# Reordering the manually scheduled prologue of the Strassen-Winograd up-projection: operand sums, splits and first matmul groups

A Trainium2 kernel in Tile, reviewed for correctness before it was run.

## The reference

~~~python
import math
import jax, jax.numpy as jnp
from jax import lax
import numpy as np
D_MODEL = 1024
BATCH = 1
SEQ = 1024
DEPTH = 1
MIX_WIDTH = D_MODEL
ATTN_WIDTH = MIX_WIDTH // 2
POOL_WIDTH = MIX_WIDTH - ATTN_WIDTH
HEAD_DIM = 64
N_HEADS = ATTN_WIDTH // HEAD_DIM
POOL_WINDOWS = (2, 4, 8, 16)
N_POOL_GROUPS = len(POOL_WINDOWS)
POOL_GROUP = POOL_WIDTH // N_POOL_GROUPS
D_FF = 4 * D_MODEL
PLE_DIM = 256
Q_BLOCK = 128
LN_EPS = 1e-5
RMS_EPS = 1e-6
DN_ALPHA = float((2 * DEPTH) ** 0.25)
DN_BETA = float((8 * DEPTH) ** -0.25)
PROJ_WIDTH = 3 * ATTN_WIDTH + POOL_WIDTH
kernel_name = "hymba_stickbreak_pool_deepnorm"
def layer_norm(x, g, b):
    xf = x.astype(jnp.float32)
    mu = jnp.mean(xf, axis=-1, keepdims=True)
    var = jnp.mean(jnp.square(xf - mu), axis=-1, keepdims=True)
    y = (xf - mu) * lax.rsqrt(var + LN_EPS)
    return (y * g.astype(jnp.float32) + b.astype(jnp.float32)).astype(x.dtype)
def stick_breaking_attention(q, k, v):
    B, H, S, Dh = q.shape
    n_blk = S // Q_BLOCK
    scale = 1.0 / math.sqrt(Dh)
    q_blocks = q.reshape(B, H, n_blk, Q_BLOCK, Dh).transpose(2, 0, 1, 3, 4)
    starts = jnp.arange(n_blk, dtype=jnp.int32) * Q_BLOCK
    k_pos = jnp.arange(S, dtype=jnp.int32)
    kf = k.astype(jnp.float32)
    vf = v.astype(jnp.float32)
    def one_block(args):
        q_blk, start = args
        z = jnp.einsum("bhqd,bhkd->bhqk", q_blk.astype(jnp.float32), kf) * scale
        q_pos = start + jnp.arange(Q_BLOCK, dtype=jnp.int32)
        mask = k_pos[None, :] < q_pos[:, None]
        log_not = jnp.where(mask, jax.nn.log_sigmoid(-z), 0.0)
        suffix = lax.cumsum(log_not, axis=3, reverse=True) - log_not
        weights = jnp.where(mask, jnp.exp(jax.nn.log_sigmoid(z) + suffix), 0.0)
        return jnp.einsum("bhqk,bhkd->bhqd", weights, vf)
    out = lax.map(one_block, (q_blocks, starts))
    return out.transpose(1, 2, 0, 3, 4).reshape(B, H, S, Dh)
def multiscale_pool(u, w_pool, pool_scale):
    B, S, _ = u.shape
    uf = u.astype(jnp.float32)
    csum = jnp.cumsum(uf, axis=1)
    pos = jnp.arange(S, dtype=jnp.int32)
    diffs = []
    for g, w in enumerate(POOL_WINDOWS):
        sl = slice(g * POOL_GROUP, (g + 1) * POOL_GROUP)
        cg = csum[..., sl]
        lag = jnp.pad(cg, ((0, 0), (w, 0), (0, 0)))[:, :S]
        count = jnp.minimum(pos + 1, w).astype(jnp.float32)[None, :, None]
        diffs.append((cg - lag) / count - uf[..., sl])
    d = jnp.stack(diffs, axis=2)
    y = jnp.einsum("bsgc,gcd->bsgd", d, w_pool.astype(jnp.float32))
    return y.reshape(B, S, POOL_WIDTH) * pool_scale.astype(jnp.float32)
def setup_inputs(seed: int = 0) -> dict:
    key = jax.random.key(seed)
    ks = jax.random.split(key, 24)
    nrm = lambda k, shape, s: jax.random.normal(k, shape, jnp.float32) * s
    L = DEPTH
    x = jax.random.normal(ks[0], (BATCH, SEQ, D_MODEL), jnp.float32)
    p = jax.random.normal(ks[1], (L, BATCH, SEQ, PLE_DIM), jnp.float32)
    emb_ln_g = 1.0 + nrm(ks[2], (D_MODEL,), 0.02)
    emb_ln_b = nrm(ks[3], (D_MODEL,), 0.02)
    col_scale = jnp.concatenate([
        jnp.ones((2 * ATTN_WIDTH,), jnp.float32),
        jnp.full((ATTN_WIDTH + POOL_WIDTH,), DN_BETA, jnp.float32)])
    w_in = nrm(ks[4], (L, D_MODEL, PROJ_WIDTH), D_MODEL ** -0.5) * col_scale
    attn_out_g = 1.0 + nrm(ks[5], (L, ATTN_WIDTH), 0.02)
    w_pool = nrm(ks[6], (L, N_POOL_GROUPS, POOL_GROUP, POOL_GROUP), POOL_GROUP ** -0.5 * DN_BETA)
    pool_scale = 1.0 + nrm(ks[7], (L, POOL_WIDTH), 0.02)
    w_out = nrm(ks[8], (L, MIX_WIDTH, D_MODEL), MIX_WIDTH ** -0.5 * DN_BETA)
    ln1_g = 1.0 + nrm(ks[9], (L, D_MODEL), 0.02)
    ln1_b = nrm(ks[10], (L, D_MODEL), 0.02)
    w_up = nrm(ks[11], (L, D_MODEL, D_FF), D_MODEL ** -0.5 * DN_BETA)
    w_down = nrm(ks[12], (L, D_FF, D_MODEL), D_FF ** -0.5 * DN_BETA)
    ln2_g = 1.0 + nrm(ks[13], (L, D_MODEL), 0.02)
    ln2_b = nrm(ks[14], (L, D_MODEL), 0.02)
    w_ple = nrm(ks[15], (L, PLE_DIM, D_MODEL), PLE_DIM ** -0.5 * DN_BETA)
    w_ple_gate = nrm(ks[16], (L, D_MODEL, D_MODEL), D_MODEL ** -0.5)
    ln3_g = 1.0 + nrm(ks[17], (L, D_MODEL), 0.02)
    ln3_b = nrm(ks[18], (L, D_MODEL), 0.02)
    return {"x": x, "p": p, "emb_ln_g": emb_ln_g, "emb_ln_b": emb_ln_b,
            "w_in": w_in, "attn_out_g": attn_out_g, "w_pool": w_pool, "pool_scale": pool_scale,
            "w_out": w_out, "ln1_g": ln1_g, "ln1_b": ln1_b, "w_up": w_up, "w_down": w_down,
            "ln2_g": ln2_g, "ln2_b": ln2_b, "w_ple": w_ple, "w_ple_gate": w_ple_gate,
            "ln3_g": ln3_g, "ln3_b": ln3_b}
def reference(x, p, emb_ln_g, emb_ln_b, w_in, attn_out_g, w_pool, pool_scale, w_out,
              ln1_g, ln1_b, w_up, w_down, ln2_g, ln2_b, w_ple, w_ple_gate, ln3_g, ln3_b):
    B, S, D = x.shape
    dt = x.dtype
    x = layer_norm(x, emb_ln_g, emb_ln_b)
    for i in range(DEPTH):
        proj = x @ w_in[i]
        q, k, v, u = jnp.split(proj, [ATTN_WIDTH, 2 * ATTN_WIDTH, 3 * ATTN_WIDTH], axis=-1)
        to_heads = lambda t: t.reshape(B, S, N_HEADS, HEAD_DIM).transpose(0, 2, 1, 3)
        o = stick_breaking_attention(to_heads(q), to_heads(k), to_heads(v))
        o = o * lax.rsqrt(jnp.mean(o * o, axis=-1, keepdims=True) + RMS_EPS)
        o = o.transpose(0, 2, 1, 3).reshape(B, S, ATTN_WIDTH) * attn_out_g[i].astype(jnp.float32)
        pooled = multiscale_pool(u, w_pool[i], pool_scale[i])
        mixed = jnp.concatenate([o, pooled], axis=-1).astype(dt) @ w_out[i]
        x = layer_norm(DN_ALPHA * x + mixed, ln1_g[i], ln1_b[i])
        h = jnp.square(jax.nn.relu(x @ w_up[i])) @ w_down[i]
        x = layer_norm(DN_ALPHA * x + h, ln2_g[i], ln2_b[i])
        ple = (p[i] @ w_ple[i]) * jax.nn.sigmoid(x @ w_ple_gate[i])
        x = layer_norm(DN_ALPHA * x + ple, ln3_g[i], ln3_b[i])
    return x
_first_inputs = setup_inputs
def setup_inputs(seed=0):
    import zlib
    import numpy as np
    out = dict(_first_inputs(seed))
    spreads = {}
    factors = {'emb_ln_g': 2.774,
     'emb_ln_b': 2.792,
     'attn_out_g': 34.875,
     'pool_scale': 42.191,
     'ln1_g': 7.969,
     'ln1_b': 8.075,
     'ln2_g': 7.829,
     'ln2_b': 8.179,
     'ln3_g': 8.266,
     'ln3_b': 8.353}
    for name, (base, spread) in spreads.items():
        noise = np.random.default_rng([zlib.crc32(name.encode()), seed]).standard_normal(out[name].shape)
        drawn = base * np.exp(spread * noise) if base else spread * noise
        out[name] = __import__('jax').numpy.asarray(drawn.astype(out[name].dtype))
    for name, factor in factors.items():
        out[name] = (out[name] * factor).astype(out[name].dtype)
    return out
_narrow_inputs = setup_inputs
def setup_inputs(seed=0):
    out = dict(_narrow_inputs(seed))
    wider = {'attn_out_g': 4.06,
     'pool_scale': 4.07,
     'ln2_g': 3.09,
     'ln2_b': 3.1,
     'ln3_g': 3.24,
     'ln3_b': 3.23}
    for name, times in wider.items():
        mean = out[name].mean()
        out[name] = (mean + times * (out[name] - mean)).astype(out[name].dtype)
    return out
_drawn_inputs = setup_inputs
def setup_inputs(seed=0):
    import zlib
    import numpy as np
    out = dict(_drawn_inputs(seed))
    spreads = {}
    factors = {}
    for name, (base, spread) in spreads.items():
        noise = np.random.default_rng([zlib.crc32(name.encode()), seed]).standard_normal(out[name].shape)
        drawn = base * np.exp(spread * noise) if base else spread * noise
        out[name] = __import__('jax').numpy.asarray(drawn.astype(out[name].dtype))
    for name, factor in factors.items():
        out[name] = (out[name] * factor).astype(out[name].dtype)
    return out
~~~

## The kernel before

This version deadlocked:

~~~text
DeadlockException: Deadlock detected!
Tile hid3_4790 (needed by I-4791, InstTensorCopy from kernel.py::610) is waiting for a slot of tag 'ra' of pool 'sb' (bufs=6); all of that tag's slots are held by hid0_4658, hid0_4688, xval_4049, xval_4086, xval_4123, xval_4362.
Tile uraw_4847 (needed by I-4848, InstDMACopy from kernel.py::58) is waiting for a slot of tag 'DG' of pool 'sb' (bufs=1); all of that tag's slots are held by uraw_4446.
If the tiles on a line above must be live at the same time, raise bufs= for their tag or give some of them another tag.
  line 1081, in kernel: with _tile.TileContext(nc, schedule_with_timeline_sim=True) as tc:
~~~

Parts that the change does not touch are left out, as marked.

~~~python
from contextlib import ExitStack
import concourse.bass as bass
import concourse.tile as tile
from concourse import mybir
from concourse.masks import make_identity
from concourse._compat import with_exitstack
F32 = mybir.dt.float32
F32R = mybir.dt.float32r
AF = mybir.ActivationFunctionType
ALU = mybir.AluOpType
AX = mybir.AxisListType
PSUM = bass.MemoryType.PSUM
DRAM = bass.MemoryType.DRAM
P = 128
S = 1024
D = 1024
NT = S // P
NK = D // P
CH = 512
NH = 8
HD = 64
FF = 4096
NF = FF // P
WINDOWS = (2, 4, 8, 16)
PAD = 16
ALPHA = float(2 ** 0.25)
LN_EPS = 1e-5
RMS_EPS = 1e-6
@with_exitstack
def hymba_layer(ctx: ExitStack, tc: tile.TileContext, x, p, emb_g, emb_b, w_in, attn_g, w_pool,
# ... lines 31 to 33 left out
    V, A, G, T = nc.vector, nc.scalar, nc.gpsimd, nc.tensor
# ... lines 35 to 37 left out
    const = ctx.enter_context(tc.tile_pool(name="const", bufs=1))
    small = ctx.enter_context(tc.tile_pool(name="small", bufs=4))
    sb = ctx.enter_context(tc.tile_pool(name="sb", bufs=1))
    pspool = ctx.enter_context(tc.tile_pool(name="ps", bufs=1, space=PSUM))
    dram = ctx.enter_context(tc.tile_pool(name="dram", bufs=1, space=DRAM))
    BUFS = {"X": 8, "K": 14, "ra": 6, "at": 4, "VS": 3, "DG": 1, "wr": 2, "wt": 4}
    def slot(tag, name, dt=F32):
        return sb.tile([P, 1024], dt, name=name, tag=tag, bufs=BUFS[tag])
    def big(name):
        return sb.tile([P, 2048], F32R, name=name, tag="X", bufs=BUFS["X"])
    def bank(tag, name="bk"):
        return pspool.tile([P, CH], F32, name=name, tag=tag, bufs=2)
    def split(src, h, l, eng=None):
        A.copy(out=h, in_=src)
        (eng or V).tensor_tensor(out=l, in0=src, in1=h.bitcast(F32), op=ALU.subtract)
    def mm3(ps, lh, ll, rh, rl, start, stop, **kw):
        T.matmul(ps, lhsT=lh, rhs=rh, start=start, stop=False, **kw)
        T.matmul(ps, lhsT=lh, rhs=rl, start=False, stop=False, **kw)
        T.matmul(ps, lhsT=ll, rhs=rh, start=False, stop=stop, **kw)
    def load(dst, src):
        nc.sync.dma_start(out=dst, in_=src)
    def load_split(src, h, l, shape=None, eng=None, raw=None):
        raw = slot("wr", "wraw") if raw is None else raw
        load(raw.rearrange(*shape[:1], **shape[1]) if shape else raw, src)
        split(raw, h, l, eng)
    def load_rows(tag, vec, name):
        t = slot(tag, name)
        load(t, vec.unsqueeze(0).broadcast_to([P, D]))
        return t
    def col_block(w, c0):
        h, l = slot("wt", "wh", F32R), slot("wt", "wl", F32R)
        sh = ("p (k c) -> p k c", dict(c=P))
        load_split(w[:, c0:c0 + P].rearrange("(k p) c -> p k c", p=P), h, l, sh)
        return h.rearrange(sh[0], **sh[1]), l.rearrange(sh[0], **sh[1])
    def norm_stats(src, tag="", st=None):
        if st is None:
            st = small.tile([P, 2, 6], F32, name="st", tag="st" + tag)
            for n in range(2):
                V.bn_stats(out=st[:, n, :], in_=src[:, n * CH:(n + 1) * CH])
        mv = small.tile([P, 2], F32, name="mv", tag="mv" + tag)
        V.bn_aggr(out=mv, in_=st)
        var = small.tile([P, 1], F32, name="var", tag="var" + tag)
        V.tensor_scalar_add(out=var, in0=mv[:, 1:2], scalar1=LN_EPS)
        rs = small.tile([P, 1], F32, name="rs", tag="rs" + tag)
# ... lines 82 to 101 left out
    ident = const.tile([P, P], F32, name="ident")
    make_identity(nc, ident)
    mhalf = const.tile([P, 16], F32, name="mhalf")
    V.memset(mhalf, -0.5)
    rc = const.tile([P, 16], F32, name="rc")
    for i in range(16):
        V.memset(rc[:, i:i + 1], 1.0 / (i + 1))
    hm = const.tile([P, 2], F32, name="hm")
# ... lines 110 to 112 left out
    eps = const.tile([P, 1], F32, name="eps")
    V.memset(eps, RMS_EPS)
    osc = const.tile([P, NK], F32, name="osc")
    xspill = dram.tile([NT, P, D], F32, name="xspill")
# ... lines 117 to 124 left out
    vspill = dram.tile([NT, P, D], F32, name="vspill")
    mspill = dram.tile([NK, P, S], F32, name="mspill")
# ... lines 127 to 224 left out
    pspill = dram.tile([NT, P, D], F32, name="pspill")
# ... lines 226 to 237 left out
    def embed(i):
        ts = slice(i % 4 * P, (i % 4 + 1) * P)
        ph, pl = pt[i // 4]
        pe = slot("wt" if i < 4 else "VS", "pe")
        for c in range(2):
            cs = slice(c * CH, (c + 1) * CH)
# ... lines 244 to 297 left out
    RATES = (0.37, 0.6)
    AHEAD = 3
# ... lines 300 to 346 left out
    def gather(k):
# ... lines 348 to 354 left out
        ob = small.tile([HD, 2 * P], F32, name="ob", bufs=2)
# ... lines 356 to 363 left out
    def rms_stats(pr):
# ... lines 365 to 368 left out
        rs = small.tile([P, 2 * NT], F32, name="rms", bufs=2)
# ... lines 370 to 392 left out
    def pool_group(g, t):
        uh, ul = t["h"], t["l"]
        w = WINDOWS[g]
        wpr = small.tile([P, P], F32, name="wpr", bufs=1)
        load(wpr, w_pool[g])
        wph = small.tile([P, P], F32R, name="wph", bufs=1)
        wpl = small.tile([P, P], F32R, name="wpl", bufs=1)
# ... lines 400 to 416 left out
        e = small.tile([P, 16], F32, name="e", bufs=2)
# ... lines 418 to 462 left out
    NG = NF // 2
# ... lines 464 to 472 left out
    OPS = {"p1": ("a11", "b11"), "p2": ("a12", "b21"), "p3": ("s4", "b22"), "p4": ("a22", "t4"),
           "p5": ("s1", "t1"), "p6": ("s2", "t2"), "p7": ("s3", "t3")}
    L, R = slice(0, CH), slice(CH, S)
    def tt(eng, o, i0, i1, op=ALU.subtract):
        eng.tensor_tensor(out=o, in0=i0, in1=i1, op=op)
    xb = {}
    def x_pair(name):
# ... lines 480 to 492 left out
    def normed(i, tps):
# ... lines 494 to 496 left out
        if i < 4:
# ... lines 498 to 500 left out
            return
        x_sum("t1", t, tps)
        x_sum("t2", t, tps)
        if i < 6:
            x_split("b22", tps[1], ts)
    def x_sum(name, t, tps=None, eng=V):
        b11, b21, t1, t2 = [xval[i][:, cs] for i in (t, t + 4) for cs in (L, R)]
        v = lambda u: u.rearrange(tokens, t=P)
        if name == "t1":
            tt(V, v(t1), tps[0], v(b11))
        elif name == "t2":
            tt(V, v(t2), tps[1], v(t1))
        elif name == "t3":
            tt(eng, b11, t2, b11)
        else:
            tt(eng, b21, b21, t2)
    def x_part(name, t):
        if name not in xb:
            xb[name] = [big(name + w).rearrange(tokens, t=CH) for w in "hl"]
        b11, b21, t1, t2 = [xval[i][:, cs] for i in (t, t + 4) for cs in (L, R)]
        ts = slice(t * P, (t + 1) * P)
        val = {"t1": t1, "t2": t2, "t3": b11, "t4": b21}[name].rearrange(tokens, t=P)
        return val, xb[name][0][:, :, ts], xb[name][1][:, :, ts]
    def x_high(name, *ts):
        for t in ts:
            val, h, l = x_part(name, t)
            A.copy(out=h, in_=val)
    def x_low(name, *ts, eng=V):
        for t in ts:
            val, h, l = x_part(name, t)
            tt(eng, l, val, h.bitcast(F32))
    wraw, wop = {}, {}
    def up_load(g, f):
# ... lines 534 to 536 left out
    def up_high(g, names, val, tag):
        h, l = slot(tag, "uh", F32R), slot(tag, "ul", F32R)
        A.copy(out=h, in_=val)
        for name, cs in zip(names, (L, R)):
            wop[g, name] = h[:, cs], l[:, cs]
        return lambda eng=V: tt(eng, l, val, h.bitcast(F32))
    lows = {}
    def up_first_high(g, tag="at"):
        lows[g, 0] = up_high(g, ("a11", "a12"), wraw[g, 0], tag)
    def up_s21(g):
        r1, r2 = wraw[g, 0], wraw[g, 1]
        s21 = wraw[g, 2] = slot("VS" if g else "wr", "s21")
        tt(V, s21[:, R], r2[:, L], r2[:, R], ALU.add)
        tt(V, s21[:, L], s21[:, R], r1[:, L])
    def up_s21_high(g):
        lows[g, 1] = up_high(g, ("s2", "s1"), wraw[g, 2], "wt")
    def up_s3(g):
        tt(V, wraw[g, 1][:, L], wraw[g, 0][:, L], wraw[g, 1][:, L])
    def up_s3_high(g):
        lows[g, 2] = up_high(g, ("s3", "a22"), wraw[g, 1], "wt")
    def up_s4(g):
        tt(V, wraw[g, 0][:, R], wraw[g, 0][:, R], wraw[g, 2][:, L])
    def up_s4_high(g):
# ... lines 560 to 562 left out
        A.copy(out=both[:, L], in_=val)
        lows[g, 3] = lambda: tt(V, both[:, R], val, both.bitcast(F32)[:, L])
    hspill = dram.tile([NG, P, 7 * CH], F32, name="hspill")
    tspill = dram.tile([NG, P, 4 * CH], F32, name="tspill")
    rspill = dram.tile([NT, P, D], F32, name="rspill")
# ... lines 568 to 598 left out
        ab = "b4" if g % 2 == 0 else "b0"
        key = {"p5": "B", "p3": "B", "p2": "C"}.get(name, "A")
        first = name in ("p1", "p5", "p2")
        if first and cols.start == 0:
            ups[g, key] = bank("b2" if key == "B" else ab, "pu")
        for k in range(4):
            xh1, xl1 = x_op(b, k)
            ks = slice(k * P, (k + 1) * P)
            mm3(ups[g, key][:, cols], wh[:, ks], wl[:, ks], xh1[:, cols], xl1[:, cols],
                first and k == 0, True, skip_group_check=not first or k > 0)
    def keep(g, name):
        A.copy(out=quarter(g, name), in_=ups[g, "A"])
    def take(g, name, key):
        o = quarter(g, name)
        tt(V, o, ups[g, key], o, ALU.add)
    def hidden_sums(g, n):
        q = lambda name: quarter(g, name)
        if n == 0:
            tt(V, q("s1"), q("a21"), q("a22"), ALU.add)
            tt(V, q("s2"), q("s1"), q("a11"))
        else:
            tt(V, q("s4"), q("a12"), q("s2"))
            tt(V, q("s3"), q("a11"), q("a21"))
    def hidden_out(g, n):
        load(hspill[g, :, n * S:min(n * S + S, 7 * CH)],
             hidden(g, n)[:, L] if n == 3 else hidden(g, n))
    g1 = load_rows("VS", ln1_g[0], "g1")
    b1 = load_rows("VS", ln1_b[0], "b1")
    x_pair("b11")
    x_pair("b21")
    xr = {}
    accs = ("b0", "b2", "b4")
    engines = {"V": V, "G": G}
    takes = ("VVVVVVVV", "GVGVGVGV", "GGVGGGVG")
    for i in range(3):
        xr[i] = slot("at", "xr")
        load(xr[i], xspill[i])
    for r0 in range(0, NT, 3):
        tiles = range(r0, min(NT, r0 + 3))
        acc = {(i, c): bank(accs[i - r0], "acc") for i in tiles for c in range(2)}
        if r0 == 3:
            x_pair("b22")
        final = r0 + 3 >= NT
        if final:
            up_load(0, 0)
            up_load(0, 1)
            up_first_high(0)
            lows[0, 0]()
        wo = {}
        for n, k in enumerate(korder):
            wo[k] = slot("wt", "wh", F32R), slot("wt", "wl", F32R)
            raw = None
            if final and n > 5:
                raw = sb.tile([P, 2048], F32, name="wraw2", tag="X", bufs=BUFS["X"])[:, 0:D]
            load_split(w_out[k * P:(k + 1) * P, :], *wo[k], eng=engines[takes[r0 // 3][n]],
                       raw=raw)
            if r0 == 0:
                mix(k)
            if final and n == NK - 2:
                continue
            for i in tiles:
                for m in (n - 1, n) if final and n == NK - 1 else (n,):
                    km, ts = korder[m], slice(i * P, (i + 1) * P)
                    wh, wl = wo[km]
                    for c in range(2):
                        cs = slice(c * CH, (c + 1) * CH)
                        mm3(acc[i, c], mixh[km][:, ts], mixl[km][:, ts], wh[:, cs], wl[:, cs],
                            m == 0, m == NK - 1)
        if final:
            x_high("t2", 0, 1)
            x_low("t2", 0, 1)
            up_load(1, 0)
            break
        for i in tiles:
            for c in range(2):
                cs = slice(c * CH, (c + 1) * CH)
                V.scalar_tensor_tensor(out=xr[i][:, cs], in0=xr[i][:, cs], scalar=ALPHA,
                                       in1=acc[i, c], op0=ALU.mult, op1=ALU.add)
            layer_norm(xr[i], xr[i], g1, b1)
            tps = [transposed(xr[i], "b6", 4 * q, 4) for q in range(2)]
            normed(i, tps)
            load(rspill[i], xr[i])
            if i + 3 < NT:
                xr[i + 3] = slot("at", "xr")
                load(xr[i + 3], xspill[i + 3])
    NS = NG // 2
    stages = (("p1", "p2"), ("p6", "p5"), ("p3", "p7"), ("p4",))
    raws = (("at", "at"), ("K", "wr"), ("wt", "wt"), ("ra", "at"))
    draw, dop, dlow = {}, {}, {}
    def down_load(s, j, q):
        g = 2 * s + q
        for side in range(2):
            raw = draw[g, j, side] = slot(raws[j][q], "draw%d" % j)
            w1, w2 = [w_down[(2 * g + f) * P:(2 * g + f + 1) * P, :] for f in range(2)]
            if side == 0:
                load(raw[:, 0:CH if j == 3 else S], hspill[g, :, j * S:min(j * S + S, 7 * CH)])
            elif j == 1:
                load(raw, tspill[g, :, 0:2 * CH])
            else:
                t3, t4 = tspill[g, :, 2 * CH:3 * CH], tspill[g, :, 3 * CH:4 * CH]
                for cs, src in zip((L, R), ((w1[:, L], w2[:, L]), None, (w2[:, R], t3),
                                            (t4,))[j]):
                    load(raw[:, cs], src)
    def down_high(s, j, q):
        g = 2 * s + q
        for side in range(2):
            raw = draw[g, j, side]
            if j == 3:
                both = slot("K", "dop", F32R)
                h, l, raw = both[:, L], both[:, R], raw[:, L]
            elif j == 2:
                h, l = slot("K", "doph", F32R), slot("K", "dopl", F32R)
            else:
                both = big("dop")
                h, l = both[:, 0:S], both[:, S:2 * S]
            A.copy(out=h, in_=raw)
            if side:
                tt(G, l, raw, h.bitcast(F32))
            else:
                dlow[g, j] = l, raw, h.bitcast(F32)
            for name, cs in zip(stages[j], (L, R)):
                dop[g, OPS[name][side]] = h[:, cs], l[:, cs]
    def down_low(s, j, q):
        tt(V, *dlow[2 * s + q, j])
    xtags = ["DG", "VS", "VS", "VS", "ra", "ra", "ra", "ra"]
    xres = {}
    def fetch_rows(i):
        xres[i] = slot(xtags[i], f"xres{i}")
        load(xres[i], rspill[i])
    ET = mybir.EngineType
    ALL = {ET.PE, ET.DVE, ET.Activation, ET.Pool, ET.SP}
    started = set()
    def into(r, t, c, src):
        i, cs = 4 * r + t, slice(c * CH, (c + 1) * CH)
        if (i, c) in started:
            V.tensor_tensor(out=xres[i][:, cs], in0=xres[i][:, cs], in1=src, op=ALU.add)
        else:
            started.add((i, c))
            V.scalar_tensor_tensor(out=xres[i][:, cs], in0=xres[i][:, cs], scalar=ALPHA,
                                   in1=src, op0=ALU.mult, op1=ALU.add)
    takers = {"p1": (0, 0), "p6": (0, 1), "p7": (1, 1), "p4": (1, 0), "p5": (1, 1), "p3": (0, 1),
              "p2": (0, 0)}
    sums = {}
    def down(s, name, t):
        a, b = OPS[name]
        ts = slice(t * P, (t + 1) * P)
        first = name in ("p1", "p5", "p2")
        key = "A" if name in ("p1", "p6", "p7", "p4") else "C" if name == "p2" else "B"
        if first:
            sums[t, key] = bank("b0" if key == "C" or key == "B" and t > 1 else
                                "b6" if key == "B" else "b2" if t < 2 else "b4", "pd")
        ps = sums[t, key]
        for q in range(2):
            (ah, al), (bh, bl) = dop[2 * s + q, a], dop[2 * s + q, b]
            mm3(ps, ah[:, ts], al[:, ts], bh, bl, first and q == 0, True,
                skip_group_check=not first or q > 0)
        r, c = takers[name]
        into(r, t, c, ps)
    SEQ = [("p1", t) for t in range(4)]
    SEQ += [(name, t) for t in range(4) for name in ("p2", "p6")]
    SEQ += [(name, t) for name in ("p5", "p3", "p7", "p4") for t in range(4)]
    PLAN = {0: [("h", 0, 2, 0)], 1: [("d", 1, 1, 0)], 2: [("l", 0, 2, 0), ("d", 1, 0, 0)],
            3: [("h", 0, 2, 1), ("d", 1, 1, 1)], 5: [("l", 0, 2, 1)], 7: [("h", 0, 3, 0)],
            8: [("d", 1, 2, 0)], 9: [("l", 0, 3, 0), ("h", 0, 3, 1)], 10: [("d", 1, 2, 1)],
            11: [("l", 0, 3, 1)], 12: [("d", 1, 0, 1)], 16: [("h", 1, 0, 0)],
            18: [("l", 1, 0, 0), ("h", 1, 0, 1)], 20: [("h", 1, 1, 0)], 21: [("l", 1, 0, 1)],
            23: [("l", 1, 1, 0), ("h", 1, 1, 1), ("d", 1, 3, 0)], 25: [("d", 1, 3, 1)],
            26: [("l", 1, 1, 1)]}
    acts = {"h": down_high, "l": down_low, "d": down_load}
    FIRST = {6: [("h", 0, 2, 0)], 8: [("l", 0, 2, 0), ("h", 0, 2, 1)], 10: [("l", 0, 2, 1)],
             12: [("h", 0, 3, 0), ("d", 1, 0, 0)], 13: [("l", 0, 3, 0)],
             14: [("h", 0, 3, 1), ("d", 1, 1, 0)], 15: [("l", 0, 3, 1), ("d", 1, 0, 1)],
             16: [("h", 1, 0, 0)], 17: [("d", 1, 1, 1)], 18: [("l", 1, 0, 0)],
             20: [("h", 1, 0, 1), ("d", 1, 2, 0)], 21: [("l", 1, 0, 1)],
             22: [("h", 1, 1, 0)], 23: [("d", 1, 2, 1)], 24: [("l", 1, 1, 0)],
             25: [("h", 1, 1, 1), ("d", 1, 3, 0)], 26: [("d", 1, 3, 1)], 27: [("l", 1, 1, 1)]}
    def beside(s, n):
        plan = (PLAN if s else FIRST).get(n, ())
        for what, nx, j, q in plan:
            if s + nx < NS:
                acts[what](s + nx, j, q)
    with tc.manual_schedule(engines=ALL):
        stats, tps = {}, {}
        def finish_rows(i):
            for c in range(2):
                cs = slice(c * CH, (c + 1) * CH)
                V.scalar_tensor_tensor(out=xr[i][:, cs], in0=xr[i][:, cs], scalar=ALPHA,
                                       in1=acc[i, c], op0=ALU.mult, op1=ALU.add)
            stats[i] = norm_stats(xr[i])
        def b22_parts(i, w):
            ts = slice(i % 4 * P, (i % 4 + 1) * P)
            h, l = xb["b22"]
            for m in range(2):
                src, hm_ = tps[i][1][:, 2 * m:2 * m + 2, :], h[m][:, :, ts]
                if w == 0:
                    A.copy(out=hm_, in_=src)
                else:
                    tt(V, l[m][:, :, ts], src, hm_.bitcast(F32))
        H0, H1 = slice(0, CH // 2), slice(CH // 2, CH)
        up_s21(0)
        x_high("t1", 0, 1)
        up_first_high(1, "wt")
        x_low("t1", 0, 1, eng=G)
        finish_rows(6)
        up_s21_high(0)
        up(0, "p1")
        lows[0, 1]()
        lows[1, 0](G)
        finish_rows(7)
        keep(0, "a11")
        up(0, "p2")
        norm_apply(xr[6], xr[6], g1, b1, stats[6])
        up(1, "p1")
        keep(1, "a11")
        take(0, "a11", "C")
        norm_apply(xr[7], xr[7], g1, b1, stats[7])
        up(1, "p2")
        for t in (0, 1):
            x_sum("t3", t, eng=G)
        for t in (0, 1):
            x_sum("t4", t, eng=G)
        tps[6] = [transposed(xr[6], "b6", 4 * q, 4) for q in range(2)]
        up(0, "p6", H0)
        normed(6, tps[6])
        x_high("t2", 2)
        b22_parts(6, 0)
        tps[7] = [transposed(xr[7], tag, 4 * q, 4) for q, tag in enumerate(("b2", "b4"))]
        normed(7, tps[7])
        x_high("t2", 3)
        x_low("t2", 2)
        b22_parts(7, 0)
        x_low("t2", 3)
        up(0, "p5", H0)
        for t in (2, 3):
            x_sum("t4", t, eng=G)
        x_high("t1", 2, 3)
        b22_parts(7, 1)
        up_s3(0)
        x_low("t1", 2, 3)
        up(0, "p6", H1)
        keep(0, "a21")
        up_s3_high(0)
        x_high("t3", 0, 1)
        x_low("t3", 0, 1, eng=G)
        for t in (2, 3):
            x_sum("t3", t)
        lows[0, 2]()
        x_high("t3", 2, 3)
        x_high("t4", 2, 3)
        x_low("t3", 2, 3)
        x_high("t4", 0, 1)
        up(0, "p5", H1)
        x_low("t4", 0, 1, 2, 3, eng=G)
        take(1, "a11", "C")
        up_s4(0)
        relu2(quarter(0, "a11"))
        b22_parts(6, 1)
        up_s4_high(0)
        lows[0, 3]()
        relu2(quarter(1, "a11"))
        down_fetch(0)
        for i in (6, 7):
            load(rspill[i], xr[i])
        for g in range(NG):
            n1, n2 = g + 1 if g + 1 < NG else None, g + 2 if g + 2 < NG else None
            m = g if g < 4 else g + 1
            if g:
                up(g, "p6")
                keep(g, "a21")
                relu2(quarter(g - 1, "a21"))
                up_s4_high(g)
                lows[g, 2]()
                if n1:
                    lows[n1, 0]()
            if n1:
                up_load(n1, 1)
                down_sums(m)
            else:
                for i in range(3):
                    fetch_rows(i)
                down_load(0, 1, 0)
            if g:
                up(g, "p5")
                lows[g, 3]()
                hidden_sums(g - 1, 0)
                hidden_out(g - 1, 1)
            if n2:
                up_load(n2, 0)
            if not n1:
                down_high(0, 0, 0)
                down_load(0, 1, 1)
            up(g, "p7")
            keep(g, "a22")
            take(g, "a22", "B")
            if g:
                hidden_sums(g - 1, 1)
                hidden_out(g - 1, 2)
            if m < NG:
                down_out(m)
            if m + 1 < NG:
                down_fetch(m + 1)
            if not n1:
                down_low(0, 0, 0)
                relu2(quarter(g, "a22"))
                down_high(0, 0, 1)
            if n1:
                if g:
                    up(n1, "p1")
                    keep(n1, "a11")
                relu2(quarter(g, "a22"))
                up_s21(n1)
                if g:
                    up(n1, "p2")
                    take(n1, "a11", "C")
                up_s21_high(n1)
                if not n2:
                    for q in range(2):
                        down_load(0, 0, q)
            up(g, "p4")
            relu2(quarter(g, "a12"), ups[g, "A"])
            hidden_out(g, 0)
            hidden_out(g, 3)
            if g == 3:
                down_sums(4)
            if n1:
                if g:
                    relu2(quarter(n1, "a11"))
                lows[n1, 1]()
                up_s3(n1)
            else:
                down_low(0, 0, 1)
                down_high(0, 1, 0)
            up(g, "p3")
            take(g, "a21", "B")
            if n1:
                up_s4(n1)
                up_s3_high(n1)
                if n2:
                    up_first_high(n2)
            else:
                down_low(0, 1, 0)
                down_high(0, 1, 1)
                fetch_rows(3)
                down_load(0, 2, 0)
            if g == 3:
                down_out(4)
                down_fetch(5)
        for s in range(NS - 1):
            for n, (name, t) in enumerate(SEQ):
                down(s, name, t)
                if s == 0:
                    g = NG - 1
                    if n == 0:
                        relu2(quarter(g, "a21"))
                        down_low(0, 1, 1)
                        down_load(0, 2, 1)
                    if n in (1, 2):
                        hidden_sums(g, n - 1)
                        hidden_out(g, n)
                    if n == 2:
                        for i in range(4, NT):
                            fetch_rows(i)
                    if n == 3:
                        down_load(0, 3, 0)
                        down_load(0, 3, 1)
                beside(s, n)
    gw, graw = [], []
    tags = iter(["at"] * 4 + ["wt"] * 4)
    g2 = load_rows("K", ln2_g[0], "g2")
    b2 = load_rows("K", ln2_b[0], "b2")
    def gate_rest(k):
        h, l = gw[k]
        G.tensor_tensor(out=l, in0=graw[k], in1=h.bitcast(F32), op=ALU.subtract)
    def gate_weights(k):
        if k < 4:
            gw.append((slot(next(tags), "gwh", F32R), slot(next(tags), "gwl", F32R)))
        else:
            both = big("gw")
            gw.append((both[:, 0:D], both[:, D:2 * D]))
        graw.append(slot("ra" if k % 4 < 2 else "wr", "graw"))
        load(graw[k], w_gate[k * P:(k + 1) * P, :])
        A.copy(out=gw[k][0], in_=graw[k])
    for k in range(4):
        gate_weights(k)
        gate_rest(k)
    x2 = {}
    def norm2(i):
        layer_norm(xres[i], xres[i], g2, b2, "2")
    def turn2(i):
        both = big("x2")
        x2[i] = [both[:, w * S:(w + 1) * S].rearrange("p (k t) -> p k t", t=P) for w in range(2)]
        tps = [transposed(xres[i], "b0", 4 * q, 4) for q in range(2)]
        for q, tp in enumerate(tps):
            A.copy(out=x2[i][0][:, 4 * q:4 * q + 4, :], in_=tp)
        return tps
    def rest2(i, tps):
        for q, tp in enumerate(tps):
            ks = slice(4 * q, 4 * q + 4)
            V.tensor_tensor(out=x2[i][1][:, ks, :], in0=tp, in1=x2[i][0].bitcast(F32)[:, ks, :],
                            op=ALU.subtract)
    def gate(i, sg, pe, cs, c, eng):
        (xh2, xl2) = x2[i]
        pg = bank("b6" if c % 2 else "b4", "pg")[:, 0:cs.stop - cs.start]
        for k in range(NK):
            mm3(pg, xh2[:, k, :], xl2[:, k, :], gw[k][0][:, cs], gw[k][1][:, cs],
                k == 0, k == NK - 1)
        A.activation(out=sg[:, cs], in_=pg, func=AF.Sigmoid)
        eng.tensor_tensor(out=sg[:, cs], in0=sg[:, cs], in1=pe[:, cs], op=ALU.mult)
    def merge(i, sg, cs):
        V.scalar_tensor_tensor(out=xres[i][:, cs], in0=xres[i][:, cs], scalar=ALPHA,
                               in1=sg[:, cs], op0=ALU.mult, op1=ALU.add)
    def store(i, cs):
        load(out[i * P:(i + 1) * P, cs], xres[i][:, cs])
    halves = (slice(0, CH), slice(CH, D))
    quarters = [slice(c, c + 256) for c in range(0, D, 256)]
    with tc.manual_schedule(engines={mybir.EngineType.PE, mybir.EngineType.DVE}):
        for n, (name, t) in enumerate(SEQ[:12]):
            down(NS - 1, name, t)
            beside(NS - 1, n)
        for k in range(4, NK):
            gate_weights(k)
        g3 = load_rows("K", ln3_g[0], "g3")
        b3 = load_rows("K", ln3_b[0], "b3")
        with tc.manual_schedule(engines={mybir.EngineType.Pool}):
            gate_rest(4)
            gate_rest(5)
            for name, t in SEQ[12:17]:
                down(NS - 1, name, t)
            norm2(0)
            gate_rest(6)
            for name, t in SEQ[17:24]:
                down(NS - 1, name, t)
            gate_rest(7)
            tps = turn2(0)
            rest2(0, tps)
            for name, t in SEQ[24:26]:
                down(NS - 1, name, t)
            norm2(1)
        for name, t in SEQ[26:]:
            down(NS - 1, name, t)
        for i in range(NT):
            last = i == NT - 1
            sg, pe = slot("K", "sg"), slot("K", "pe")
            load(pe, pspill[i])
            if not last:
                gate(i, sg, pe, halves[0], 0, G)
                tps = turn2(i + 1)
                gate(i, sg, pe, halves[1], 1, G)
            if i:
                layer_norm(xres[i - 1], xres[i - 1], g3, b3)
                store(i - 1, slice(0, D))
            if not last:
                rest2(i + 1, tps)
# ... lines 1052 to 1055 left out
        st = small.tile([P, 4, 6], F32, name="st", tag="st4")
# ... lines 1057 to 1061 left out
_INS = ['x', 'p', 'emb_ln_g', 'emb_ln_b', 'w_in', 'attn_out_g', 'w_pool', 'pool_scale', 'w_out',
        'ln1_g', 'ln1_b', 'w_up', 'w_down', 'ln2_g', 'ln2_b', 'w_ple', 'w_ple_gate',
        'ln3_g', 'ln3_b']
_OUTS = [((1, 1024, 1024), 'float32')]
def kernel(**inputs):
# ... lines 1067 to 1073 left out
    for name in _INS:
        a = _np.ascontiguousarray(inputs[name])
        arrays[f"in_{name}_dram"] = a
        args.append(nc.dram_tensor(f"in_{name}_dram", a.shape, _mybir.dt.from_np(a.dtype), kind="ExternalInput").ap())
    for i, (shape, dtype) in enumerate(_OUTS):
        dt = _mybir.dt.from_np(_np.dtype(dtype))
        args.append(nc.dram_tensor(f"out_{i}_dram", shape, dt, kind="ExternalOutput").ap())
# ... lines 1081 to 1086 left out
~~~

## The change

The change lets the prologue of the up-projection run without exhausting the six `ra` slots. The `t3` and `t4` operands of token tile 0 are summed, rounded and split before the first products, so `xval[0]` is finished and its slot can go to the first `hid3` tile. The splits of `t1` and of the second weight group are redistributed between Vector and Pool to balance the two engines. The set of operand pieces computed stays the same.

~~~diff
--- before.py
+++ after.py
@@ -795,29 +795,34 @@
                 else:
                     tt(V, l[m][:, :, ts], src, hm_.bitcast(F32))
         H0, H1 = slice(0, CH // 2), slice(CH // 2, CH)
         up_s21(0)
+        x_sum("t3", 0, eng=G)
+        x_sum("t4", 0, eng=G)
+        up_first_high(1, "wt")
         x_high("t1", 0, 1)
-        up_first_high(1, "wt")
-        x_low("t1", 0, 1, eng=G)
+        x_high("t3", 0)
+        x_high("t4", 0)
+        up_s21_high(0)
         finish_rows(6)
-        up_s21_high(0)
+        x_low("t3", 0, eng=G)
+        x_low("t4", 0, eng=G)
         up(0, "p1")
+        lows[1, 0]()
+        x_low("t1", 0)
+        finish_rows(7)
         lows[0, 1]()
-        lows[1, 0](G)
-        finish_rows(7)
+        x_low("t1", 1, eng=G)
         keep(0, "a11")
         up(0, "p2")
         norm_apply(xr[6], xr[6], g1, b1, stats[6])
         up(1, "p1")
         keep(1, "a11")
         take(0, "a11", "C")
         norm_apply(xr[7], xr[7], g1, b1, stats[7])
         up(1, "p2")
-        for t in (0, 1):
-            x_sum("t3", t, eng=G)
-        for t in (0, 1):
-            x_sum("t4", t, eng=G)
+        x_sum("t3", 1, eng=G)
+        x_sum("t4", 1, eng=G)
         tps[6] = [transposed(xr[6], "b6", 4 * q, 4) for q in range(2)]
         up(0, "p6", H0)
         normed(6, tps[6])
         x_high("t2", 2)
@@ -837,19 +842,19 @@
         x_low("t1", 2, 3)
         up(0, "p6", H1)
         keep(0, "a21")
         up_s3_high(0)
-        x_high("t3", 0, 1)
-        x_low("t3", 0, 1, eng=G)
+        x_high("t3", 1)
+        x_low("t3", 1, eng=G)
         for t in (2, 3):
             x_sum("t3", t)
         lows[0, 2]()
         x_high("t3", 2, 3)
         x_high("t4", 2, 3)
         x_low("t3", 2, 3)
-        x_high("t4", 0, 1)
+        x_high("t4", 1)
         up(0, "p5", H1)
-        x_low("t4", 0, 1, 2, 3, eng=G)
+        x_low("t4", 1, 2, 3, eng=G)
         take(1, "a11", "C")
         up_s4(0)
         relu2(quarter(0, "a11"))
         b22_parts(6, 1)
~~~

## The check

The check is the build for the chip, then a run in the instruction-level simulator with its race detector on. The run must end, and the outputs must be finite and agree with the reference within bounds. The ways it can end:

A. it passes
B. a data race: two accesses to the same memory (SBUF, PSUM or DRAM) that nothing orders, a PSUM bank conflict among them
C. a semaphore race: a wait that different increments can meet, or an increment or clear that is not ordered with a wait and can change what the wait sees
D. deadlock or hang: instructions wait on each other for ever, whether the build finds the cycle, the simulator stops, or the run times out
E. NaN or inf turns up in an output or on the way
F. wrong values: finite, but they differ from the reference by more than the check allows
G. a read of memory that was never written or still holds another tile's data, or an access out of bounds
H. the build refuses the kernel: no space, an operand or instruction that the hardware rules do not allow, or a check of the builder such as low-precision accumulation
I. the chip stops the program with an error

## The review, before the run

**The old cycle.** Line 610 is the copy in `keep`. Tile `hid3_4790` is therefore first written by `keep(0, "a21")`, and the slots were held by four `xval` plus `hid0` of groups 0 and 1. On ACT, in program order, the `x_high("t3", ...)` that would retire an `xval` stood behind that copy. Now `x_sum`, `x_high` and `x_low` of `t3` and `t4` for tile 0 all precede it. The last reader is `x_low("t4", 0, eng=G)`, so `xval[0]` retires and `ra` needs exactly 6. `uraw_4847` waited for `lows[0, 2]()`, behind the same copy, so it clears too.

**X slots (8).** `t2`, `t1`, `t3` and `t4` take two each, which is 8. They now fill before `keep(0, "a21")`. The earlier holders appear to be the mix tiles and two `wraw2` (allocation partly unseen). The final `w_out` matmuls and splits end those, and they wait for nothing in the prologue.

**wt slots (4).** `up_first_high(1, "wt")` and `up_s21_high(0)` with their two lows make 4. `up_s3_high(0)` reuses the group 1 pair after `up(1, "p2")`. No cycle.

**Engine order.** Pool runs `x_sum` t3/t4 of tile 0, then their lows, then `x_low("t1", 1)`. Each waits only for earlier work. `lows[1, 0]()` precedes `up(1, "p1")`; `lows[0, 1]()` precedes `p6`.

**Coverage.** High and low of t1, t2, t3 and t4 each occur once for tiles 0 to 3. `t3` overwrites `b11` and `t4` overwrites `b21` only after `normed(4)` consumed `b11` for `t1`. No stale or unwritten piece found.

**Down phase.** The K count peaks at 8 + 4 + 2 = 14. `ra` holds 4 `xres` plus 2 raws. The explicit calls, `FIRST` and `PLAN` load, round and split each stage before use.

**Banks.** `acc[6]` and `acc[7]` use b0 and b2. Group 0 starts in b4. Group 1 takes b0 after `finish_rows(6)`. Tile orders readers and writers.

**Least trusted place: the halved `p5` of group 0.** `up` starts a group with `first and k == 0`, whatever `cols` is. `up(0, "p5", H0)` allocates bank B, starts it, and fills columns 0:256. `up(0, "p5", H1)` then issues another start in that same bank at its own k = 0.

By the Trainium skill's page "PSUM — Partial Sum Buffer", a start clears the written-bits of the whole 2 KiB bank on the written quadrants, and leaves the data. Columns 0:256 keep `p5`, but their bits are now clear.

`take(0, "a22", "B")` still reads correct data. Then `up(0, "p3")` runs without a start and must add onto B. On columns 256:512 it adds. On 0:256 its first matmul overwrites, so B holds `p3` alone. `take(0, "a21", "B")` then gives U2 + p3 instead of U2 + p5 + p3 for 256 token columns of 128 hidden units.

Nothing repairs this. `skip_group_check` only silences a check, and H0 was already closed by `stop=True`. The halves of `p6` are safe because they never start. Groups 1 and up run `p5` on all columns with one start.

The damage is finite. About 128 of 4096 hidden units are wrong for those tokens, which is on the order of 15 to 20 percent of `h` there. That survives the later norms. The diff leaves these lines as they were, and the previous build stopped before any run could show it. The main doubt is whether the simulator clears bits bank-wide.

**Numerics otherwise.** The same three-product split is used, and moving a subtraction between Pool and Vector does not change the formula.

Chances: A 0.37, B 0.02, C 0.01, D 0.11, E 0.01, F 0.45, G 0.01, H 0.01, I 0.01.

Forecast: F

## The result

The version gave wrong values.

~~~text
output 0 (1, 1024, 1024): relative error 1.857e-01 (under 2e-2 is asked for); farthest at (0, 598, 171): 9.637271881103516 for -7.189155101776123
~~~

## The repair

A later version passed the same check. Against the failing version:

~~~diff
--- before.py
+++ after.py
@@ -599,19 +599,20 @@
         ab = "b4" if g % 2 == 0 else "b0"
         key = {"p5": "B", "p3": "B", "p2": "C"}.get(name, "A")
         first = name in ("p1", "p5", "p2")
         if first and cols.start == 0:
             ups[g, key] = bank("b2" if key == "B" else ab, "pu")
         for k in range(4):
             xh1, xl1 = x_op(b, k)
             ks = slice(k * P, (k + 1) * P)
             mm3(ups[g, key][:, cols], wh[:, ks], wl[:, ks], xh1[:, cols], xl1[:, cols],
-                first and k == 0, True, skip_group_check=not first or k > 0)
+                first and k == 0 and cols.start == 0, True,
+                skip_group_check=not first or k > 0 or cols.start > 0)
     def keep(g, name):
         A.copy(out=quarter(g, name), in_=ups[g, "A"])
     def take(g, name, key):
         o = quarter(g, name)
         tt(V, o, ups[g, key], o, ALU.add)
     def hidden_sums(g, n):
         q = lambda name: quarter(g, name)
         if n == 0:
             tt(V, q("s1"), q("a21"), q("a22"), ALU.add)
@@ -637,19 +638,18 @@
         tiles = range(r0, min(NT, r0 + 3))
         acc = {(i, c): bank(accs[i - r0], "acc") for i in tiles for c in range(2)}
         if r0 == 3:
             x_pair("b22")
         final = r0 + 3 >= NT
         if final:
             up_load(0, 0)
             up_load(0, 1)
             up_first_high(0)
-            lows[0, 0]()
         wo = {}
         for n, k in enumerate(korder):
             wo[k] = slot("wt", "wh", F32R), slot("wt", "wl", F32R)
             raw = None
             if final and n > 5:
                 raw = sb.tile([P, 2048], F32, name="wraw2", tag="X", bufs=BUFS["X"])[:, 0:D]
             load_split(w_out[k * P:(k + 1) * P, :], *wo[k], eng=engines[takes[r0 // 3][n]],
                        raw=raw)
             if r0 == 0:
@@ -790,18 +790,19 @@
             h, l = xb["b22"]
             for m in range(2):
                 src, hm_ = tps[i][1][:, 2 * m:2 * m + 2, :], h[m][:, :, ts]
                 if w == 0:
                     A.copy(out=hm_, in_=src)
                 else:
                     tt(V, l[m][:, :, ts], src, hm_.bitcast(F32))
         H0, H1 = slice(0, CH // 2), slice(CH // 2, CH)
         up_s21(0)
+        lows[0, 0]()
         x_sum("t3", 0, eng=G)
         x_sum("t4", 0, eng=G)
         up_first_high(1, "wt")
         x_high("t1", 0, 1)
         x_high("t3", 0)
         x_high("t4", 0)
         up_s21_high(0)
         finish_rows(6)
         x_low("t3", 0, eng=G)
@@ -816,30 +817,30 @@
         up(0, "p2")
         norm_apply(xr[6], xr[6], g1, b1, stats[6])
         up(1, "p1")
         keep(1, "a11")
         take(0, "a11", "C")
         norm_apply(xr[7], xr[7], g1, b1, stats[7])
         up(1, "p2")
         x_sum("t3", 1, eng=G)
         x_sum("t4", 1, eng=G)
+        up(0, "p6", H0)
         tps[6] = [transposed(xr[6], "b6", 4 * q, 4) for q in range(2)]
-        up(0, "p6", H0)
         normed(6, tps[6])
         x_high("t2", 2)
         b22_parts(6, 0)
+        up(0, "p5", H0)
         tps[7] = [transposed(xr[7], tag, 4 * q, 4) for q, tag in enumerate(("b2", "b4"))]
         normed(7, tps[7])
         x_high("t2", 3)
         x_low("t2", 2)
         b22_parts(7, 0)
         x_low("t2", 3)
-        up(0, "p5", H0)
         for t in (2, 3):
             x_sum("t4", t, eng=G)
         x_high("t1", 2, 3)
         b22_parts(7, 1)
         up_s3(0)
         x_low("t1", 2, 3)
         up(0, "p6", H1)
         keep(0, "a21")
         up_s3_high(0)
~~~

## Which parts matter

Each of these was run through the same check:

- only the part of the repair at lines 608 to 608 (from `first and k == 0, True, skip_group_check=not first or k > 0)`) of the failing version: passed the check
- only the part of the repair at lines 646 to 646 (from `lows[0, 0]()`) of the failing version: was refused by the build ("  line 1085, in kernel: with _tile.TileContext(nc, schedule_with_timeline_sim=True) as tc:")
- only the part of the repair at lines 799 to 799 (from `x_sum("t3", 0, eng=G)`) of the failing version: gave wrong values, as before
- only the part of the repair at lines 825 to 826 (from `tps[6] = [transposed(xr[6], "b6", 4 * q, 4) for q in range(2)]`) of the failing version: gave wrong values, as before
- only the part of the repair at lines 830 to 830 (from `tps[7] = [transposed(xr[7], tag, 4 * q, 4) for q, tag in enumerate(("b`) of the failing version: gave wrong values, as before

## Why

The fault is in `up`, on lines the change left alone. It starts an accumulation with `first and k == 0`, whatever columns are asked for. The prologue runs `p5` of group 0 in two halves, `up(0, "p5", H0)` and later `up(0, "p5", H1)`. Both write one bank, because a bank is taken only under `if first and cols.start == 0`. That bank therefore gets two starts.

A start clears the written-bits of the whole 2 KiB bank on the written quadrants, and leaves the data. The order in bank B is:

1. H0 at k = 0 starts. Columns 0:256 accumulate `p5` and their bits are set.
2. H1 at k = 0 starts again. The bits of 0:256 are cleared, though their data stays. Columns 256:512 accumulate `p5`.
3. `take(0, "a22", "B")` reads the bank. All of `p5` is still there, so this sum is right.
4. `up(0, "p3")` issues no start. On 256:512 it adds to `p5`. On 0:256 its first matmul finds clear bits and overwrites; the rest add to that. Those columns now hold `p3` alone.
5. `take(0, "a21", "B")` adds this to the copy that `keep(0, "a21")` made, giving U2 + p3 where U2 + p5 + p3 is wanted.

In the Winograd form this quarter is the product C12: the first hidden block of the group and the second half of the tokens. `t1` is formed as the transposed later tile less `b11`, so column j of the product is token 512 + j. The lost columns are tokens 512 to 767. The tool's farthest element is token 598, inside that range. The values are finite, so the check reports a relative error of 1.857e-01.

Groups 1 and up call `p5` on all columns at once. The halves of `p6` never start, since `p6` is not in `first`.

The cure is the line `first and k == 0 and cols.start == 0, True,`, with its companion `skip_group_check=not first or k > 0 or cols.start > 0)`. H1 then issues no start. Its columns still have the clear bits that H0's start left, so its first matmul overwrites, as wanted. The bits of 0:256 stay set for `p3`. The part at line 608 alone passed, so it is sufficient. It changes the start flag the matmul carries and does not merely quiet a check; the start term was not run without its `skip_group_check` companion.

None of the other parts that were run alone passed; the removal of the later `up(0, "p5", H0)` was not run alone. Adding `lows[0, 0]()` at line 799 alone, moving `up(0, "p6", H0)` alone and adding the earlier `up(0, "p5", H0)` at line 830 alone each gave wrong values as before. Removing `lows[0, 0]()` at line 646 alone was refused by the build. That removal takes away the call which writes the low part of the first operand, but the printed line does not give the build's reason.

The evidence does not settle how the size of the error follows from the lost term, nor how many tokens were wrong: only one position is printed. The bodies of `x_op` and `quarter` and the head of `up` are left out above.

## On a chip

The fault would do harm on a chip: the sums come out wrong and no error is raised. This rests on the Trainium skill's page "PSUM — Partial Sum Buffer", which reports as measured on trn2 that a start clears the bits of the whole bank on the written quadrants and that a later matmul without a start overwrites where the bit is clear. No chip run is shown.

## The review in hindsight

The review named the cause and chose the right letter. The deciding step was reading `up` with its column argument: "`up` starts a group with `first and k == 0`, whatever `cols` is", and then following bank B past the correct read for `a22` to `p3`, which must add onto it.

It stopped at "256 token columns". The definition of `t1` in `x_sum` would have placed them at tokens 512 to 767.

It also asserted that the damage "survives the later norms" from a rough estimate, without working it through. The estimate was for `h` on the affected tokens, while the tool's 1.857e-01 is for the output by a measure that is not shown, so the result does not confirm the estimate.

## What to carry to other kernels

When a matmul group that uses a start is split by columns within one PSUM bank, on the same quadrants, and a later matmul without a start must still add onto the earlier columns, check that the start flag is on the first matmul issued there and on none of the later pieces, and that this matmul is issued before them. A start clears the written-bits of the whole bank on the quadrants it writes, so a second start leaves earlier columns readable but makes a later accumulation overwrite them.

Follow such a bank to its last accumulating matmul; a correct read in between proves little. When a change removes a deadlock, check the untouched lines as well, since the earlier version never ran to show their faults.
